# A change to a kernel

A Trainium2 kernel in raw Bass. Each change is traced through the code before it is run; then its result is given, and at the end why.

## The inputs

From the reference program:

~~~python
D_MODEL = 2048
BATCH = 1
SEQ = 256
DEPTH = 1
DEC_BATCH = 1
DEC_SEQ = 64
PAST_LEN = 256
CHUNK = 64
N_HEADS = 8
QK_NOPE = 128
ROPE_DIM = 64
V_DIM = 128
Q_LORA = 512
KV_LORA = 512
ATTN_W = N_HEADS * V_DIM
CONV_CH = D_MODEL - ATTN_W
D_MIX = ATTN_W + CONV_CH
CONV_W = 3
D_IN = Q_LORA + KV_LORA + ROPE_DIM + 3 * CONV_CH
IN_SPLITS = (Q_LORA, Q_LORA + KV_LORA, Q_LORA + KV_LORA + ROPE_DIM,
             Q_LORA + KV_LORA + ROPE_DIM + CONV_CH, Q_LORA + KV_LORA + ROPE_DIM + 2 * CONV_CH)
N_GROUPS = 4
EXPERTS_PER_GROUP = 8
N_EXPERTS = N_GROUPS * EXPERTS_PER_GROUP
TOP_K = 2
D_FF_EXPERT = 512
MOE_BLOCK = 128
QBLK = 128
ROPE_THETA = 10000.0
EPS = 1e-6
ATTN_SCALE = (QK_NOPE + ROPE_DIM) ** -0.5
kernel_name = 'hymba_mla_shortconv_hiermoe_stream_step'
~~~

The reference program's inputs, by name, type and shape:

~~~text
x_prompt: float32 [1, 256, 2048]
x_sample: float32 [1, 64, 2048]
cache_kv_latent: float32 [1, 1, 256, 512]
cache_k_rope: float32 [1, 1, 256, 64]
state_conv: float32 [1, 1, 2, 1024]
norm_mix: float32 [1, 2048]
w_in: float32 [1, 2048, 4160]
norm_q: float32 [1, 512]
w_uq: float32 [1, 512, 1536]
norm_kv: float32 [1, 512]
w_uk: float32 [1, 512, 8, 128]
w_uv: float32 [1, 512, 8, 128]
conv_w: float32 [1, 3, 1024]
norm_attn_out: float32 [1, 1024]
norm_conv_out: float32 [1, 1024]
w_o: float32 [1, 2048, 2048]
norm_ffn: float32 [1, 2048]
w_router_group: float32 [1, 2048, 4]
b_router_group: float32 [1, 4]
w_router_expert: float32 [1, 2048, 4, 8]
b_router_expert: float32 [1, 4, 8]
w_gate: float32 [1, 32, 2048, 512]
w_up: float32 [1, 32, 2048, 512]
w_down: float32 [1, 32, 512, 2048]
norm_final: float32 [2048]
~~~

## The kernel

This version passes the check below. Parts that the changes do not touch are left out, as marked.

~~~python
from contextlib import ExitStack
import concourse.bass as bass
from concourse import mybir
F32 = mybir.dt.float32
F32R = mybir.dt.float32r
I32 = mybir.dt.int32
U32 = mybir.dt.uint32
ALU = mybir.AluOpType
ACT = mybir.ActivationFunctionType
AX = mybir.AxisListType.X
P = 128
D = 2048
# ... lines 13 to 22 left out
KC = D // P
# ... lines 24 to 26 left out
NE = G * EPG
FF = 512
B = 32
MAXB = -(-T // B)
EPS = 1e-6
SCALE = float(QKD) ** -0.5
SLOTS = 6
SLOT = 4096
# ... lines 35 to 40 left out
C_FOLD, C_THR, C_IOTA, C_COS = 640, 704, 704 + MAXB, 704 + MAXB + P
# ... lines 42 to 59 left out
def psum_jobs():
    jobs = [("par", "act")]
    jobs += [(f"xt{c}", "dve") for c in range(KC)]
# ... lines 63 to 91 left out
def trunk_layer_kernel(nc: bass.Bass, a):
# ... lines 93 to 95 left out
    for name, engine in jobs:
# ... lines 97 to 112 left out
    with ExitStack() as ctx:
# ... lines 114 to 118 left out
        ring = sb("ring", [P, SLOTS, SLOT])
        assert nc.sbuf_base == ring_at + 4 * SLOTS * SLOT
        hreg = sb("hreg", [P, 3 * D])
        r2 = sb("r2", [P, 3 * D])
        assert nc.sbuf_base == ring_at + 4 * (SLOTS * SLOT + 6 * D)
        parts_at = ring_at + 4 * SPLIT_SLOTS * SLOT
        hreg_at = ring_at + 4 * SLOTS * SLOT
        w_hi = nc.alloc_sbuf_tensor_at("w_hi", [P, 2, KC, P], F32R, offset=parts_at)
        w_lo = nc.alloc_sbuf_tensor_at("w_lo", [P, 2, KC, P], F32R, offset=parts_at + 4 * 2 * KC * P)
        xT_lo = nc.alloc_sbuf_tensor_at("xT_lo", [P, KC, T], F32R, offset=hreg_at)
        xT_hi = nc.alloc_sbuf_tensor_at("xT_hi", [P, KC, T], F32R, offset=hreg_at + 4 * 3 * D)
        mix = sb("mix", [P, KC, T])
        assert nc.sbuf_base == ring_at + 4 * (SLOTS * SLOT + 6 * D + KC * T)
# ... lines 132 to 139 left out
        tables = sb("tables", [1, 4, NE], I32)
# ... lines 141 to 144 left out
        mix_at = hreg_at + 4 * 6 * D
        o_hi = nc.alloc_sbuf_tensor_at("o_hi", [P, 4, 2, 512], F32R, offset=parts_at)
        o_lo = nc.alloc_sbuf_tensor_at("o_lo", [P, 4, 2, 512], F32R, offset=parts_at + 4 * SLOT)
        m_hi = nc.alloc_sbuf_tensor_at("m_hi", [P, KC, SEQ], F32R, offset=parts_at - 4 * SLOT)
        m_lo = nc.alloc_sbuf_tensor_at("m_lo", [P, KC, T], F32R, offset=mix_at)
        spare_at = parts_at - 4 * SLOT
        half_slot = 4 * SLOT // 2
        r2_at, ckv_at = hreg_at + 4 * 3 * D, mix_at + 4 * KC * T
# ... lines 153 to 169 left out
        xnorm = [mflat[:, 0:D], mflat[:, D:2 * D], work[:, 1408:1408 + D]]
# ... lines 171 to 181 left out
        rot_b = mix[:, KC - 1, :]
# ... lines 183 to 202 left out
        xn = r2[:, :].rearrange("p (i c q) -> p i c q", i=3, c=KC)
        wr = krt[:, 0:KC * 36].rearrange("p (c e) -> p c e", c=KC)
        brow = const[:, C_ALL - 36:C_ALL]
        gain = ckv[:, :, :].rearrange("p c t -> p (c t)")[:, 0:D]
# ... lines 207 to 230 left out
        cmp = work[:, w0 + 576:w0 + 576 + NE * (MAXB - 1)].rearrange("p (e j) -> p e j", e=NE)
        w0 += 576 + NE * (MAXB - 1)
# ... lines 233 to 236 left out
        gate_b = nc.alloc_sbuf_tensor_at("gate_b", [P, 2 * SLOT], F32, offset=mix_at)
        b_end = 2 * SLOT - KC * T - LC * KEYS
        gain_last = ring[:, 0, 0:D]
        gain_third = ring[:, 0, D:D + 1024].rearrange("p (j q) -> p j q", j=2)
        third_out = work[:, 0:1024].rearrange("p (j q) -> p j q", j=2)
        third = ps[:, THIRD_BANK:THIRD_BANK + 2, :]
        xg = cq[:, :, :].rearrange("p c t -> p (c t)")[:, b_end:b_end + 512].rearrange("p (c j s) -> p c j s", c=4, j=4)
# ... lines 244 to 253 left out
        hTs = work[:, 3536:3536 + MAXB * 4 * B].rearrange("p (b q) -> p b q", b=MAXB)
        hT = work[:, 4816:4816 + 4 * B]
# ... lines 256 to 259 left out
        slot_full = [sem(f"slot_full{i}") for i in range(SLOTS)]
# ... lines 261 to 277 left out
        s_xagain, s_router, s_gffn, s_gfin = sem("s_xagain"), sem("s_router"), sem("s_gffn"), sem("s_gfin")
# ... lines 279 to 284 left out
        gate_b_full, down_last = sem("gate_b_full"), [sem(f"down_last{c}") for c in range(1, 4)]
# ... lines 286 to 288 left out
        gate_done, up_done, down_done = sem("gate_done"), sem("up_done"), sem("down_done")
# ... lines 290 to 306 left out
        def claim(pe, name):
            before = before_of[name]
            if before is not None:
                engine = dict(jobs)[before]
                pe.wait_ge(drained[engine], drain_count[before])
# ... lines 312 to 314 left out
        def expert_count(s):
            return 16 + 32 * sum(1 for k in range(W_END) if slot_of_item(k) == s) - 16 * (s == 0)
        def wslot(n):
            return ring[:, slot_of_item(n), :]
        def w_raw(u, half):
            _, n, col, width = splits[u]
            w = wslot(n)[:, 0:KC * (256 if width == P else width)].rearrange("p (c n) -> p c n", c=KC)
# ... lines 322 to 335 left out
        def phase1_weights():
            def cols(n, first, count, last):
                v = wslot(n)[:, 0:KC * count].rearrange("p (c n) -> p c n", c=KC)
                return n, [(v[:, k:k + 8, :], w_in[:, k:k + 8, first:first + count]) for k in (0, 8)], last
            for m in range(2):
                yield cols(W_CQ + m, 256 * m, 256, f"cq{2 * m + 1}")
            for m in range(2):
                yield cols(W_KV + m, QL + 256 * m, 256, f"ckv{2 * m + 1}")
            yield cols(W_KR, QL + KL, ROPE, "kr")
            base = QL + KL + ROPE
            for j in range(NCH // 2):
                for k, (first, job) in enumerate(((base + CH, "C"), (base + 2 * CH, "h"), (base, "B"))):
                    yield cols(W_CONV + 3 * j + k, first + 256 * j, 256, f"{job}{2 * j + 1}")
            v = wslot(W_UV).rearrange("p (c n) -> p c n", c=LC)
            yield W_UV, [(v[:, k:k + 2, :], w_uv[:, k:k + 2, :]) for k in (0, 2)], "V4_1"
            for p in range(H // 2):
                s = wslot(W_PAIR + p)
                yield W_PAIR + p, [
                    (s[:, 0:1536].rearrange("p (c n) -> p c n", c=LC), w_uq[:, :, 2 * QKD * p:2 * QKD * (p + 1)]),
                    (s[:, 1536:2560].rearrange("p (c n) -> p c n", c=LC), w_uk[:, :, 256 * p:256 * (p + 1)]),
                ], f"K{2 * p + 1}_1"
            for n in range(4):
                for half in range(2):
                    v = wslot(W_O + 2 * n + half).rearrange("p (c n) -> p c n", c=8)
                    k0 = 8 * (1 - half)
                    yield W_O + 2 * n + half, [
                        (v[:, k:k + 4, :], w_o[:, k0 + k:k0 + k + 4, 512 * n:512 * n + 512]) for k in (0, 4)
                    ], (f"half{n}" if half == 0 else f"wo{n}_2")
        w1 = list(phase1_weights())
        assert [n for n, _, _ in w1] == list(range(W_END))
        def rows_of(m, w):
            return w.rearrange("(p c) n -> p (c n)", c=KC if m < 2 else 4)
        def late_loads(sp):
            sp.wait_ge(psum_full, full(f"K{H - 1}_1"))
            sp.dma_start(gain, a["norm_ffn"].to_broadcast([P, D])).then_inc(s_gffn, 16)
            sp.wait_ge(psum_full, full(f"PV{H - 1}"))
            sp.wait_ge(s_stage, 64)
            sp.wait_ge(ssq_full, 4)
            for i, (t0, tn) in enumerate(TILES):
                sp.dma_start(xtile[0:tn, i, :], x_src[i]).then_inc(s_xagain, 16)
            sp.dma_start(wr[:, :, 0:G], a["w_router_group"][0].rearrange("(c p) e -> p c e", p=P)).then_inc(s_router, 16)
            sp.dma_start(wr[:, :, G:G + NE],
                         a["w_router_expert"][0].rearrange("(c p) g e -> p c (g e)", p=P)).then_inc(s_router, 16)
            sp.dma_start(brow[:, 0:G], a["b_router_group"].to_broadcast([P, G])).then_inc(s_router, 16)
            sp.dma_start(brow[:, G:G + NE],
                         a["b_router_expert"].rearrange("a g e -> a (g e)").to_broadcast([P, NE])).then_inc(s_router, 16)
        used_by = {n: last for n, _, last in w1}
        item_before = {}
        holder = {s: None for s in range(SLOTS)}
        for n in range(W_END):
            item_before[n] = holder[slot_of_item(n)]
            holder[slot_of_item(n)] = n
        def wait_slot_free(sp, last):
            if last in split_index:
                sp.wait_ge(w_lo_ready, 2 * split_index[last] + 2)
            elif last.startswith("half"):
# ... lines 392 to 397 stand in the diff
            for i, (t0, tn) in enumerate(TILES):
                sp.dma_start(xnorm[i][0:tn, :], x_src[i]).then_inc(s_x[i], 16)
            for n, parts, _ in w1:
                if item_before[n] is not None:
                    wait_slot_free(sp, used_by[item_before[n]])
                for half, (dst, src) in enumerate(parts):
                    sp.dma_start(dst, src).then_inc(first_half if n == half == 0 else slot_full[slot_of_item(n)], 16)
                if n == W_CQ:
                    sp.dma_start(const[:, P:C_ALL], a["const"][:, P:C_ALL]).then_inc(s_const, 16)
                if n == W_O + 2:
                    late_loads(sp)
            for i in (2, 0, 1, 3, 4, 5):
                wait_slot_free(sp, used_by[holder[i]] if i < SPLIT_SLOTS - 1 else "wo3_2")
                src = rows_of(i // 2, a[("w_gate", "w_up", "w_down")[i // 2]][0, 0])
                sp.dma_start(ring[:, i, :], src[:, SLOT * (i % 2):SLOT * (i % 2 + 1)]).then_inc(slot_full[i], 16)
            sp.wait_ge(hg_ready, 12)
            sp.dma_start(gate_b[:, :], rows_of(0, a["w_gate"][0, 1])).then_inc(gate_b_full, 16)
# ... lines 415 to 455 stand in the diff
            sp.wait_ge(fin_ready, 3)
            for k in range(2):
                out = a["y_sample"][0].rearrange("t (j k q) -> t k j q", k=2, q=512)[:, k]
                sp.dma_start(out, third_out[64 * k:64 * k + 64]).then_inc(s_final, 16)
            sp.wait_ge(s_final, 64)
            sp.wait_ge(s_out, 64)
            sp.wait_ge(s_stage, 64)
        @block.gpsimd
        def _(pool):
            pool.dma_start(par_rows[P_CO:P_CO + 8, :], a["norm_conv_out"].rearrange("a (c p) -> (a c) p", p=P)).then_inc(s_par_pool, 16)
            pool.dma_start(par_rows[P_CONV:P_CONV + 24, :],
                           a["conv_w"][0].rearrange("j (c p) -> (j c) p", p=P)).then_inc(s_par_pool, 16)
            pool.dma_start(par_rows[P_ST:P_ST + 16, :],
                           a["state_conv"][0, 0].rearrange("j (c p) -> (j c) p", p=P)).then_inc(s_par_pool, 16)
            pool.wait_ge(s_x[2], 16)
            pool.dma_start(cstage, a["cache_kv_latent"][0, 0].rearrange("(i p) l -> p i l", p=P)).then_inc(s_cache, 16)
            for k in range(2):
                pool.dma_start(ckrstage[:, :, ROPE * k:ROPE * (k + 1)],
                               a["cache_k_rope"][0, 0].rearrange("(i p) r -> p i r", p=P)).then_inc(s_cache, 16)
            steps = [0]
            for which, (squares, last) in enumerate(((sq_q, "cq3"), (sq_kv, "ckv3"))):
                pool.wait_ge(drained["act"], drain_count[last])
                for m in range(1, LC):
                    ins = pool.tensor_tensor(squares[:, 0, :], squares[:, 0, :], squares[:, m, :], ALU.add)
                    if m < LC - 1:
                        steps[0] += 1
                        ins.then_inc(pool_step, 1)
                        pool.wait_ge(pool_step, steps[0])
                ins.then_inc(sq_summed, 1)
            pool.wait_ge(drained["act"], drain_count["okr"])
            pool.dma_start(a["kv_prompt"][0, 0].rearrange("(i p) l -> p i l", p=P), okv[:, 0:2, :]).then_inc(s_out, 16)
            pool.dma_start(a["kv_sample"][0, 0], okv[0:64, 2, :]).then_inc(s_out, 16)
            pool.dma_start(a["kr_prompt"][0, 0].rearrange("(i p) r -> p i r", p=P), okr[:, 0:2, :]).then_inc(s_out, 16)
            pool.dma_start(a["kr_sample"][0, 0], okr[0:64, 2, :]).then_inc(s_out, 16)
            def running_sum(acc, count, ready, summed):
                for c in range(count):
                    ready(c)
                    src = sq[:, c % 2, :]
                    if c:
                        pool.wait_ge(summed, c)
                        ins = pool.tensor_tensor(acc, acc, src, ALU.add)
                    else:
                        ins = pool.tensor_copy(acc, src)
                    ins.then_inc(summed, 1)
            running_sum(acc_conv, NCH, lambda c: pool.wait_ge(conv_squared, c + 1), conv_summed)
            pool.wait_ge(drained["act"], drain_count["ulast"])
            for s, name in enumerate(("conv_prompt", "conv_sample")):
                for k in range(2):
                    r = 2 * s + k
                    pool.dma_start(a[name][0, 0, k:k + 1].rearrange("a (c p) -> (a c) p", p=P),
                                   hreg[8 * r:8 * r + 8, 5120:5120 + P]).then_inc(s_stage, 16)
            running_sum(acc_att, H, lambda h: pool.wait_ge(drained["act"], drain_count[f"PV{h}"]), heads_summed)
            pool.wait_ge(down_last[2], 17)
            pool.dma_start(gain_last, a["norm_final"].rearrange("(a d) -> a d", a=1).to_broadcast([P, D])).then_inc(s_gfin, 16)
            for k in range(2):
                src = a["norm_final"].rearrange("(a j k q) -> a k j q", a=1, k=2, q=512)[:, k]
                pool.dma_start(gain_third[64 * k:64 * k + 64], src.to_broadcast([64, 2, 512])).then_inc(s_gfin, 16)
        @block.tensor
        def _(pe):
            def wait_weights(n):
                pe.wait_ge(slot_full[slot_of_item(n)], slot_count(n))
            pe.wait_ge(s_ident, 16)
            pe.wait_ge(s_par, 16 * 5)
            pe.wait_ge(s_par_pool, 16 * 3)
            pe.transpose(claim(pe, "par")[:, 0:P_ALL], par_rows, ident[0:P_ALL, 0:P_ALL]).then_inc(psum_full, 1)
            def token_tile_T(c, i):
                t0, tn = TILES[i]
                return pe.transpose(bank(f"xt{c}")[:, t0:t0 + tn], xnorm[i][0:tn, P * c:P * (c + 1)], ident[0:tn, 0:tn])
            for i in range(2):
                pe.wait_ge(x_scaled, i + 1)
                for c in range(RB):
                    if i == 0:
                        claim(pe, f"xt{c}")
                    token_tile_T(c, i)
            pe.wait_ge(x_scaled, 3)
            for c in range(KC):
                if c >= RB:
                    claim(pe, f"xt{c}")
                    token_tile_T(c, 0)
                    token_tile_T(c, 1)
                token_tile_T(c, 2).then_inc(psum_full, 1)
            def project(name):
                b = claim(pe, name)
                u = split_index[name]
                width = splits[u][3]
                for c in range(KC):
                    if c % 8 == 0:
                        pe.wait_ge(w_lo_ready, 2 * u + 1 + c // 8)
                    if u == 0:
                        pe.wait_ge(drained["dve"], drain_count[f"xt{c}"])
                    hi, lo = w_hi[:, u % 2, c, 0:width], w_lo[:, u % 2, c, 0:width]
                    out = b[0:width, 0:T]
                    pe.matmul(out, hi, xT_hi[:, c, :], start=c == 0, stop=False)
                    pe.matmul(out, hi, xT_lo[:, c, :], start=False, stop=False)
                    last = pe.matmul(out, lo, xT_hi[:, c, :], start=False, stop=c == KC - 1)
                last.then_inc(psum_full, 1)
            def sum_squares(summed, count, src, bank):
                pe.wait_ge(summed, count)
                pe.matmul(ps[:, bank, 0:T], ones[:, :], src, start=True, stop=True).then_inc(ssq_full, 1)
            for m in range(LC):
                project(f"cq{m}")
            for m in range(LC):
                project(f"ckv{m}")
                if m == 1:
                    pe.wait_ge(s_ones, 2)
                    sum_squares(sq_summed, 1, sq_q[:, 0, :], SSQ_BANK)
            project("kr")
            pe.wait_ge(s_cache, 48)
            for i in range(2):
                b = claim(pe, f"cc{i}")
                for c in range(LC):
                    last = pe.transpose(b[:, P * c:P * (c + 1)], cstage[:, i, P * c:P * (c + 1)], ident)
# ... lines 568 to 684 left out
            def output_pair(n, half, j0):
# ... lines 686 to 690 left out
                for j in (j0, j0 + 1):
                    c = 8 * (1 - half) + j
                    first, final = half == 0 and j == 0, half == 1 and j == 7
                    for i in range(2):
                        rows = slice(P * i, P * (i + 1))
                        hi, lo = o_hi[:, v % 4, j % 2, :], o_lo[:, v % 4, j % 2, :]
                        pe.matmul(b[i], m_hi[:, c, rows], hi, start=first, stop=False)
# ... lines 698 to 747 left out
                    last = pe.transpose(b[:, c * tn:(c + 1) * tn], xtile[0:tn, i, f:f + P], ident[0:tn, 0:tn])
                last.then_inc(psum_full, 1)
            def router_logits(n, i):
                tn = TILES[i][1]
                pe.wait_ge(drained["act"], drain_count[f"rt{n}_{i}"])
                for c in range(4):
                    last = pe.matmul(ps[0:tn, ACC_BANK, 36 * i:36 * i + 36], rtb[(3 * n + i) % 2][:, c, 0:tn], wr[:, 4 * n + c, :],
                                     start=n == 0 and i == 0 and c == 0, stop=n == 3 and c == 3, skip_group_check=True)
                last.then_inc(logits_full, 1)
            def router(n):
                router_transpose(n, 0)
                router_transpose(n, 1)
                router_logits(n, 0)
                router_transpose(n, 2)
                router_logits(n, 1)
                router_logits(n, 2)
            for n in range(4):
                output(n)
                if n == 0:
                    pe.wait_ge(rooted, 2)
                else:
                    if n == 1:
                        pe.wait_ge(wr_scaled, 1)
                    router(n - 1)
            router(3)
            def keep_clock(count, b):
                for _ in range(count):
                    pe.matmul(ps[:, b, :], ident, const[:, 0:512], start=True, stop=True)
            keep_clock(4, SSQ_BANK)
            pe.wait_ge(hot_ready, 1)
            tri = const[:, C_TRI:C_TRI + P]
            b = ps[:, SSQ_BANK, :]
            pe.matmul(b[:, 0:32], tri, hot2[:, 0, :], start=True, stop=True)
            pe.matmul(b[:, 32:64], ones[:, :], hot2[:, 0, :], start=True, stop=False)
            pe.matmul(b[:, 32:64], tri, hot2[:, 1, :], start=False, stop=True)
            pe.matmul(b[0:64, 64:96], ones[:, 0:64], hot2[:, 0, :], start=True, stop=False)
            pe.matmul(b[0:64, 64:96], ones[:, 0:64], hot2[:, 1, :], start=False, stop=False)
            pe.matmul(b[0:64, 64:96], tri[0:64, 0:64], hot2[0:64, 2, :], start=False, stop=True).then_inc(route_pe, 1)
            for i, (t0, tn) in enumerate(TILES):
                last = pe.matmul(ps[:, ACC_BANK, 0:NE], ones[0:tn, :], hot2[0:tn, i, :], start=i == 0, stop=i == 2)
            last.then_inc(route_pe, 1)
            def gather(pk, bank, signal):
                for i, (t0, tn) in enumerate(TILES):
                    for j in range(4):
                        last = pe.matmul(ps[B * j:B * (j + 1), bank, :], pk[0:tn, i, :],
                                         xn[0:tn, i, 4 * j:4 * j + 4, :].rearrange("t c q -> t (c q)"), start=i == 0, stop=i == 2)
                last.then_inc(signal, 1)
            def gathered_T(src, bank, signal):
                for c in range(4):
                    last = pe.transpose(ps[:, bank, P * c:P * (c + 1)], src[:, P * c:P * (c + 1)], ident)
                last.then_inc(signal, 1)
            def gates_T(src, signal):
# ... lines 800 to 819 stand in the diff
                return last
            def fold(m):
                for c in range(4):
# ... lines 823 to 835 stand in the diff
                return last
            def combine(it):
                def result(i, n, u):
                    pe.matmul(ps[:, COMB_BANKS[u], :], gT[B * n:B * (n + 1), P * i:P * (i + 1)], yb[B * n:B * (n + 1), :],
                              start=True, stop=True).then_inc(comb_full, 1)
                for u in range(6):
                    result(u // 4, u % 4, u)
                for n in range(4):
                    rows = slice(64 * (n % 2), 64 * (n % 2) + 64)
                    last = pe.matmul(ps[rows, THIRD_BANK + n // 2, :], gT[B * n:B * (n + 1), SEQ:T], yb[B * n:B * (n + 1), :],
                                     start=False, stop=True, skip_group_check=True)
                last.then_inc(third_full, 1)
# ... lines 848 to 862 stand in the diff
                    pe.wait_ge(h_copied, it * 2 + 1)
                    pe.wait_ge(hT_ready, it + 1)
                    fold(0).then_inc(folded, 1)
# ... lines 866 to 877 stand in the diff
                    pe.wait_ge(hT_ready, after + 1)
                    pe.wait_ge(comb_added, it * 8 + 4)
# ... lines 880 to 886 stand in the diff
                    pe.wait_ge(comb_added, it * 8 + 8)
                    combine(it)
            for c in range(3):
                pe.sem_inc(down_last[c], 1)
            keep_clock(3, 5)
            pe.wait_ge(pick_ready, 1)
            gather(pickr, 0, gathered)
            pe.wait_ge(g_copied, 1)
            gathered_T(gsb, 1, transposed)
            pe.wait_ge(routed, 2)
# ... lines 897 to 905 stand in the diff
            pe.wait_ge(comb_added, total * 8 + 3)
            pe.wait_ge(fin_squared, 1)
            pe.matmul(ps[:, 4, 0:1], const[:, C_DUP:C_DUP + P], xss[:, 2:3], start=True, stop=True).then_inc(third_summed, 1)
        @block.scalar
        def _(act):
            def drain(name, ins):
                ins.then_inc(drained["act"], 1)
            act.dma_start(ident, a["const"][:, C_ID:C_ID + P]).then_inc(s_ident, 16)
            loads = ((P_MIX, a["norm_mix"], 16), (P_Q, a["norm_q"], 4), (P_KV, a["norm_kv"], 4),
                     (P_AO, a["norm_attn_out"], 8), (P_FFN, a["norm_ffn"], 16))
            for first, src, n in loads:
                act.dma_start(par_rows[first:first + n, :], src.rearrange("a (c p) -> (a c) p", p=P)).then_inc(s_par, 16)
            act.wait_ge(s_ones, 2)
            act.activation(small[:, 63:64], eps_col, ACT.Sqrt)
            for i, (t0, tn) in enumerate(TILES):
                act.wait_ge(s_x[i], 16)
                act.activation(hreg[0:tn, 0:D], xnorm[i][0:tn, :], ACT.Square, accum_out=xss[0:tn, i:i + 1]).then_inc(x_squared, 1)
                act.wait_ge(x_squared, i + 1)
                act.activation(xsd[0:tn, i:i + 1], xss[0:tn, i:i + 1], ACT.Sqrt, bias=eps_col[0:tn, :], scale=1.0 / D).then_inc(x_rooted, 1)
            act.wait_ge(psum_full, full("par"))
            drain("par", act.copy(par[:, :], bank("par")[:, 0:P_ALL]))
            def split_hi(u, halves=(0, 1)):
                if u >= len(splits):
                    return
                _, n, _, width = splits[u]
                if u == 0 and halves == (0,):
                    act.wait_ge(first_half, 16)
                else:
                    act.wait_ge(slot_full[slot_of_item(n)], slot_count(n))
                if u >= 2:
                    act.wait_ge(psum_full, full(splits[u - 2][0]))
                for half in halves:
                    act.copy(w_hi[:, u % 2, 8 * half:8 * half + 8, 0:width], w_raw(u, half)).then_inc(w_hi_ready, 1)
            for c in range(KC):
                if c == 4:
                    split_hi(0, (0,))
                if c == 10:
                    split_hi(0, (1,))
                act.wait_ge(psum_full, full(f"xt{c}"))
                act.activation(xT_hi[:, c, :], bank(f"xt{c}")[:, 0:T], ACT.Copy, scale=par[:, P_MIX + c:P_MIX + c + 1]).then_inc(xT_hi_ready, 1)
            split_hi(1)
            def root_of(which, src, width):
                act.activation(rs, src, ACT.Sqrt, bias=eps_col[:, :], scale=1.0 / width).then_inc(rooted, 1)
            def latent(name, dst, sqd):
                for m in range(LC):
                    split_hi(split_index[f"{name}{m}"] + 2)
                    if name == "ckv" and m == 3:
                        act.wait_ge(ssq_full, 1)
                        root_of("q", ps[:, SSQ_BANK, 0:T], QL)
                    act.wait_ge(psum_full, full(f"{name}{m}"))
                    act.copy(dst[:, m, 0:T], bank(f"{name}{m}")[:, 0:T])
                    drain("", act.activation(sqd[:, m, :], bank(f"{name}{m}")[:, 0:T], ACT.Square))
# ... lines 958 to 972 left out
            def values_hi(first, end):
                act.wait_ge(slot_full[slot_of_item(W_UV)], slot_count(W_UV))
                act.wait_ge(w_lo_ready, 2 * split_index[f"h{NCH - 1}"] + 2)
                for c in range(first, end):
                    act.copy(wv_hi[:, c, :], wv_raw[:, c, :]).then_inc(wv_hi_ready, 1)
            def queries_hi(p):
                act.wait_ge(slot_full[slot_of_item(W_PAIR + p)], slot_count(W_PAIR + p))
# ... lines 980 to 1035 left out
            def exps(h):
# ... lines 1037 to 1041 left out
                def e(out, src, r0, rn, col):
                    return act.activation(out, src, ACT.Exp, bias=nb_[i][r0:r0 + rn, col:col + 1], scale=SCALE,
# ... lines 1044 to 1060 left out
            def w_o_hi(first, end):
                for v in range(first, end):
                    act.wait_ge(slot_full[slot_of_item(W_O + v // 4)], slot_count(W_O + v // 4))
# ... lines 1064 to 1118 left out
            act.activation(hsd, hsum, ACT.Sqrt, bias=eps_col[:, :], scale=1.0 / D).then_inc(route_act, 1)
# ... lines 1120 to 1123 left out
            def copy_gathered(dst, bank, src_full, value, signal):
                act.wait_ge(src_full, value)
                act.copy(dst, ps[:, bank, :]).then_inc(signal, 1)
            def copy_xT(dst, bank, src_full, value, signal):
                act.wait_ge(src_full, value)
                act.copy(dst.rearrange("p c j s -> p (c j s)"), ps[:, bank, :]).then_inc(signal, 1)
            def copy_half(m, bank, signal):
                act.copy(hsb[m].rearrange("p c q -> p q c"), ps[:, bank, :].rearrange("p (q c) -> p q c", c=4)).then_inc(signal, 1)
            def silu(signal):
                act.activation(sil, ps[:, 3, 0:256].rearrange("p (c m s) -> p c m s", c=4, m=2)[:, :, 0, :], ACT.Silu).then_inc(signal, 1)
            copy_gathered(gsb, 0, gathered, 1, g_copied)
            copy_xT(xg, 1, transposed, 1, xg_ready)
            act.wait_ge(routed, 2)
            with act.Fori(0, NE) as e:
                first = act.value_load(tables[0:1, 0, bass.ds(e, 1)], min_val=0, max_val=NE + 20)
                count = act.value_load(tables[0:1, 1, bass.ds(e, 1)], min_val=1, max_val=MAXB)
                with act.Fori(0, count) as k:
                    it = first + k
                    act.wait_ge(gate_done, it + 1)
# ... lines 1143 to 1146 left out
                    act.wait_ge(up_done, it + 1)
                    copy_xT(xg, 1, transposed, it + 2, xg_ready)
                    copy_half(1, 4, h_copied)
                after = first + count
                with act.Fori(0, count) as k:
                    it = first + k
                    act.wait_ge(hT_ready, after + 1)
                    act.copy(hT, hTs[:, bass.ds(k, 1), :].rearrange("p b q -> p (b q)")).then_inc(h_picked, 1)
                    act.wait_ge(gt_full, it + 1)
                    act.copy(gT, ps[:, 0, 0:T]).then_inc(gt_copied, 1)
                    act.wait_ge(down_done, it + 1)
                    act.copy(yb, ps[:, 4, :]).then_inc(y_copied, 1)
            before = act.value_load(tables[0:1, 0, NE - 1:NE], min_val=0, max_val=NE + 20)
            count = act.value_load(tables[0:1, 1, NE - 1:NE], min_val=1, max_val=MAXB)
            total = before + count
# ... lines 1162 to 1164 left out
            for i in range(2):
                act.wait_ge(comb_added, total * 8 + 4 * (i + 1))
                act.activation(r2[:, D * (i + 1):D * (i + 2)], xtile[:, i, :], ACT.Square, accum_out=xss[:, i:i + 1]).then_inc(fin_squared, 1)
                act.wait_ge(fin_squared, i + 2)
                act.activation(xsd[:, i:i + 1], xss[:, i:i + 1], ACT.Sqrt, bias=eps_col, scale=1.0 / D).then_inc(fin_rooted, 1)
            act.wait_ge(third_summed, 1)
            act.activation(xsd[:, 2:3], ps[:, 4, 0:1], ACT.Sqrt, bias=eps_col, scale=1.0 / D).then_inc(fin_rooted, 1)
        @block.vector
        def _(dve):
# ... lines 1174 to 1206 left out
            for c in range(KC):
# ... lines 1208 to 1214 left out
            def scale_chunks(which, chunks, gains):
                dve.wait_ge(rooted, which)
                link(dve.reciprocal(rs, rs))
                for m, dst in enumerate(chunks):
                    dve.scalar_tensor_tensor(dst, dst, par[:, gains + m:gains + m + 1], rs, ALU.mult, ALU.mult).then_inc(normed, 1)
# ... lines 1220 to 1257 left out
            def values_lo(first, end):
                for c in range(first, end):
# ... lines 1260 to 1312 left out
            def mix_low(v):
                c = (v + NCH) % KC
                dve.wait_ge(m_hi_ready, v + 1)
                dve.tensor_tensor(m_lo[:, c, 0:SEQ], mix[:, c, 0:SEQ], m_hi[:, c, :].bitcast(F32), ALU.subtract).then_inc(m_lo_ready, 1)
            def w_o_low(first, end):
                for v in range(first, end):
                    dve.wait_ge(o_hi_ready, v + 1)
                    dve.tensor_tensor(o_lo[:, v % 4], o_raw(v), o_hi[:, v % 4].bitcast(F32), ALU.subtract).then_inc(o_lo_ready, 1)
            def maxima(h):
# ... lines 1322 to 1324 left out
                for out, src in ((mx[i][0:64, 0:1], a_[0:64, 0:64]), (mx[i][64:128, 0:1], a_[64:128, 0:128]),
                                 (mx[i][0:64, 1:2], a_[0:64, 128:320]), (mx[i][64:128, 1:2], a_[64:128, 128:384])):
                    dve.tensor_reduce(out, src, AX, ALU.max)
# ... lines 1328 to 1366 left out
            for n in range(4):
                f = slice(512 * n, 512 * n + 512)
                if n == 1:
                    dve.wait_ge(s_router, 64)
                    dve.tensor_tensor(wr, wr, par[:, P_FFN:P_FFN + KC].unsqueeze(2).to_broadcast([P, KC, G + NE]), ALU.mult).then_inc(wr_scaled, 1)
                w_o_low(8 * n + (3 if n else 8), min(8 * n + 11, 32))
                for i, (t0, tn) in enumerate(TILES):
# ... lines 1374 to 1382 left out
                    dve.tensor_tensor(xn[0:tn, i, :, 32 * n:32 * n + 32].rearrange("t c q -> t q c"),
                                      h.rearrange("t (q c) -> t q c", c=KC), gain[0:tn, f].rearrange("t (q c) -> t q c", c=KC),
                                      ALU.mult).then_inc(hg_ready, 1)
            dve.tensor_scalar(tables[0:1, 2, :], const[0:1, C_IOTA:C_IOTA + NE], float(NE - 1), 16.0, ALU.is_equal, ALU.mult)
# ... lines 1387 to 1392 left out
            for i, (t0, tn) in enumerate(TILES):
                b = ps[0:tn, ACC_BANK, 36 * i:36 * i + 36]
                for dst, c0, cn in ((lg, 0, G), (le, G, NE)):
                    last = dve.scalar_tensor_tensor(dst[0:tn, i, 0:cn], b[:, c0:c0 + cn], hrs[0:tn, i:i + 1],
# ... lines 1397 to 1404 left out
            dve.tensor_tensor(gx, lg[:, :, 0:G], m8[:, :, 0:1].to_broadcast([P, 3, G]), ALU.subtract).then_inc(route_in, 1)
            link(dve.tensor_copy(gidx, i8[:, 0, :, 0]))
            iota = const[:, C_IOTA:C_IOTA + NE]
            link(dve.tensor_tensor(ghot, iota[:, 0:G].unsqueeze(1).to_broadcast([P, 3, G]),
                                   gidx.unsqueeze(2).to_broadcast([P, 3, G]), ALU.is_equal))
            gsel = prod_flat[:, 0:96].rearrange("p (i g e) -> p i g e", i=3, g=G)
            link(dve.tensor_tensor(gsel, le.rearrange("p i (g e) -> p i g e", g=G),
                                   ghot.unsqueeze(3).to_broadcast([P, 3, G, EPG]), ALU.mult))
# ... lines 1413 to 1421 left out
            link(dve.scalar_tensor_tensor(eid, gidx.unsqueeze(2).to_broadcast([P, 3, 2]), float(EPG), eidx, ALU.mult, ALU.add))
            link(dve.tensor_tensor(hot, iota.unsqueeze(1).unsqueeze(1).to_broadcast([P, 3, 2, NE]),
                                   eid.unsqueeze(3).to_broadcast([P, 3, 2, NE]), ALU.is_equal))
# ... lines 1425 to 1437 left out
            link(dve.tensor_tensor(prod, hot, slot_of.unsqueeze(2).to_broadcast([P, 3, 2, NE]), ALU.mult))
            link(dve.tensor_reduce(rank, prod, AX, ALU.add))
            link(dve.scalar_tensor_tensor(place, eid, float(B), rank, ALU.mult, ALU.add))
            def matches(link, where, eq):
                link(dve.tensor_tensor(eq, const[:, C_IOTA:C_IOTA + B].unsqueeze(1).unsqueeze(1).to_broadcast([P, 3, 2, B]),
                                       where.unsqueeze(3).to_broadcast([P, 3, 2, B]), ALU.is_equal))
            def pick_tokens(link, eq, pick, pickr, signal):
                link(dve.tensor_tensor(pick, eq[:, :, 0, :], eq[:, :, 1, :], ALU.add))
                dve.tensor_tensor(pickr, pick, hrs.unsqueeze(2).to_broadcast([P, 3, B]), ALU.mult).then_inc(signal, 1)
            def pick_gates(link, eq, gpick, signal):
                link(dve.tensor_tensor(eq, eq, gate.unsqueeze(3).to_broadcast([P, 3, 2, B]), ALU.mult))
                g = [eq[:, :, k, :].unsqueeze(2).to_broadcast([P, 3, 4, B]) for k in range(2)]
                dve.tensor_tensor(gpick.rearrange("p i (r s) -> p i r s", r=4), g[0], g[1], ALU.add).then_inc(signal, 1)
# ... lines 1451 to 1455 left out
            def times_up(out, signal):
                dve.tensor_tensor(out, sil, ps[:, 3, 0:256].rearrange("p (c m s) -> p c m s", c=4, m=2)[:, :, 1, :],
                                  ALU.mult).then_inc(signal, 1)
# ... lines 1459 to 1461 left out
            link(dve.tensor_tensor(cmp, ps[:, ACC_BANK, 0:NE].unsqueeze(2).to_broadcast([P, NE, MAXB - 1]),
                                   const[:, C_THR:C_THR + MAXB - 1].unsqueeze(1).to_broadcast([P, NE, MAXB - 1]), ALU.is_gt))
# ... lines 1464 to 1466 left out
            dve.tensor_tensor(tables[0:1, 0, :], xexcl[0:1, :], iota[0:1, :], ALU.add).then_inc(routed, 1)
            dve.tensor_scalar(tables[0:1, 1, :], extra[0:1, :], 1.0, None, ALU.add).then_inc(routed, 1)
            dve.sem_inc(hT_ready, 1)
            dve.sem_inc(comb_added, 8)
            link(dve.tensor_tensor(prod, hot, xexcl.unsqueeze(1).unsqueeze(1).to_broadcast([P, 3, 2, NE]), ALU.mult))
# ... lines 1472 to 1481 left out
            with dve.Fori(0, NE) as e:
                first = dve.value_load(tables[0:1, 0, bass.ds(e, 1)], min_val=0, max_val=NE + 20)
                count = dve.value_load(tables[0:1, 1, bass.ds(e, 1)], min_val=1, max_val=MAXB)
                with dve.Fori(0, count) as k:
                    it = first + k
# ... lines 1487 to 1493 left out
                    times_up(hTs[:, bass.ds(k, 1), :].rearrange("p b (c s) -> p (b c) s", c=4), hT_ready)
# ... lines 1495 to 1499 left out
                with dve.Fori(0, count) as k:
                    it = first + k
# ... lines 1502 to 1512 left out
            dve.wait_ge(s_gfin, 48)
            for i in range(3):
                dve.wait_ge(fin_rooted, i + 1)
                link(dve.reciprocal(xrs[:, i:i + 1], xsd[:, i:i + 1]))
                if i < 2:
                    dve.scalar_tensor_tensor(xtile[:, i, :], xtile[:, i, :], xrs[:, i:i + 1], gain_last, ALU.mult, ALU.mult).then_inc(fin_ready, 1)
                else:
                    dve.scalar_tensor_tensor(third_out, third, xrs[:, 2:3], gain_third, ALU.mult, ALU.mult).then_inc(fin_ready, 1)
def shape_constants():
# ... lines 1522 to 1538 left out
    c[:, C_THR:C_THR + MAXB - 1] = B * np.arange(1, MAXB)
# ... lines 1540 to 1544 left out
_INS = ["x_prompt", "x_sample", "cache_kv_latent", "cache_k_rope", "state_conv", "norm_mix", "w_in", "norm_q",
        "w_uq", "norm_kv", "w_uk", "w_uv", "conv_w", "norm_attn_out", "norm_conv_out", "w_o", "norm_ffn",
        "w_router_group", "b_router_group", "w_router_expert", "b_router_expert", "w_gate", "w_up", "w_down",
        "norm_final"]
_OUTS = {
    "y_prompt": (1, SEQ, D), "y_sample": (1, DEC, D),
# ... lines 1551 to 1567 left out
~~~

## The check

Each version is built for the chip and then run in the instruction-level simulator with its race detector on. The run must end, and the outputs must be finite and agree with the reference within bounds. A version can fail by a data race, a semaphore race, a deadlock, NaN or inf, wrong values, a read of memory that it has not written, or a refusal by the build. The simulator fills memory that was never written with NaN and refuses most reads of bytes that still belong to an earlier tile.

## Change 1, to the kernel above

~~~diff
--- before.py
+++ after.py
@@ -392,6 +392,9 @@
                 sp.wait_ge(wo_half_used, int(last[4:]) + 1)
             else:
                 sp.wait_ge(psum_full, full(last))
+        def buffer(i):
+            return gate_b[:, :] if i == 3 else ring[:, 2 * i:2 * i + 2, :].rearrange("p s n -> p (s n)")
+        buffer_full = [slot_full[0], slot_full[2], slot_full[4], gate_b_full]
         block = ctx.enter_context(nc.Block())
         @block.sync
         def _(sp):
@@ -415,41 +418,25 @@
             sp.wait_ge(routed, 2)
             def expert_rows(name, m, e):
                 return rows_of(m, a[name][0, bass.ds(e, 1)].rearrange("a b c -> (a b) c"))
-            def load_gate(e, before, dst, signal):
-                sp.wait_ge(gate_done, before)
-                sp.dma_start(dst, expert_rows("w_gate", 0, e)).then_inc(signal, 16)
-            def load_up(e, before):
-                sp.wait_ge(up_done, before)
-                sp.dma_start(ring[:, 2:4, :].rearrange("p s n -> p (s n)"), expert_rows("w_up", 1, e)).then_inc(slot_full[2], 16)
-            def load_down(e, before):
-                sp.wait_ge(down_done, before)
-                sp.dma_start(ring[:, 4:6, :].rearrange("p s n -> p (s n)"), expert_rows("w_down", 2, e)).then_inc(slot_full[4], 16)
+            def load_next(e, r, before):
+                sp.wait_ge((gate_done, up_done, down_done)[r % 3], before)
+                m = (r + 4) % 3
+                sp.dma_start(buffer(r % 4), expert_rows(("w_gate", "w_up", "w_down")[m], m, e + (r + 4) // 3)).then_inc(buffer_full[r % 4], 16)
             def blocks_before(e):
                 return sp.value_load(tables[0:1, 0, bass.ds(e, 1)], min_val=1, max_val=NE + 20)
-            gate_a = ring[:, 0:2, :].rearrange("p s n -> p (s n)")
-            with sp.Fori(1, NE - 3, 2) as e:
-                before = blocks_before(e)
-                load_gate(e + 1, before, gate_a, slot_full[0])
-                load_up(e, before)
-                load_down(e, before)
-                before = blocks_before(e + 1)
-                load_gate(e + 2, before, gate_b[:, :], gate_b_full)
-                load_up(e + 1, before)
-                load_down(e + 1, before)
-            before = blocks_before(NE - 3)
-            load_gate(NE - 2, before, gate_a, slot_full[0])
-            load_up(NE - 3, before)
-            load_down(NE - 3, before)
-            before = blocks_before(NE - 2)
-            load_up(NE - 2, before)
-            load_down(NE - 2, before)
-            load_gate(NE - 1, before, gate_b[:, :], gate_b_full)
-            before = blocks_before(NE - 1)
-            load_up(NE - 1, before)
-            sp.wait_ge(down_done, before)
+            with sp.Fori(0, NE - 7, 4) as e:
+                for r in range(12):
+                    if r % 3 == 0:
+                        before = blocks_before(e + (r // 3 + 1))
+                    load_next(e, r, before)
+            for r in range(7):
+                if r % 3 == 0:
+                    before = blocks_before(NE - 4 + r // 3 + 1)
+                load_next(NE - 4, r, before)
+            sp.wait_ge(up_done, before)
             for c in range(4):
-                sp.dma_start(ring[:, 4 + c // 2, D * (c % 2):D * (c % 2 + 1)],
-                             rows_of(2, a["w_down"][0, NE - 1])[:, D * c:D * (c + 1)]).then_inc(down_last[c - 1] if c else slot_full[4], 16)
+                sp.dma_start(buffer(3)[:, D * c:D * (c + 1)],
+                             rows_of(2, a["w_down"][0, NE - 1])[:, D * c:D * (c + 1)]).then_inc(down_last[c - 1] if c else buffer_full[3], 16)
             for i, (t0, tn) in enumerate(TILES[0:2]):
                 sp.wait_ge(fin_ready, i + 1)
                 sp.dma_start(a["y_prompt"][0][t0:t0 + tn, :], xtile[:, i, :]).then_inc(s_final, 16)
@@ -800,20 +787,13 @@
                 for i, (t0, tn) in enumerate(TILES):
                     last = pe.transpose(ps[:, 0, t0:t0 + tn], src[0:tn, i, :], ident[0:tn, 0:tn])
                 last.then_inc(signal, 1)
-            def gate_full(e, odd):
-                if odd:
-                    pe.wait_ge(gate_b_full, e * 8 + 8)
-                else:
-                    pe.wait_ge(slot_full[0], e * 8 + expert_count(0))
-                    pe.wait_ge(slot_full[1], expert_count(1))
-            def matrix_full(m, e):
-                pe.wait_ge(slot_full[2 * m], e * 16 + expert_count(2 * m))
-                pe.wait_ge(slot_full[2 * m + 1], expert_count(2 * m + 1))
-            def gate_or_up(x, m, odd, bank):
-                if m == 0 and odd:
-                    w = gate_b[:, :].rearrange("p (c n) -> p c n", c=KC)
-                else:
-                    w = ring[:, 2 * m:2 * m + 2, :].rearrange("p s (c n) -> p (s c) n", c=8)
+            def matrix_full(e, n):
+                i = n % 4
+                pe.wait_ge(buffer_full[i], e * 12 + 16 * (n // 4) + (16 if i == 3 else expert_count(2 * i)))
+                if i < 3:
+                    pe.wait_ge(slot_full[2 * i + 1], expert_count(2 * i + 1))
+            def gate_or_up(x, n, bank):
+                w = buffer(n % 4).rearrange("p (c n) -> p c n", c=KC)
                 for k in range(KC):
                     r = B * (k % 4)
                     last = pe.matmul(ps[r:r + B, bank, :], x[:, k % 4, k // 4, :], w[:, k, :], start=k < 4, stop=k >= KC - 4)
@@ -823,13 +803,13 @@
                     last = pe.matmul(ps[:, 3, 64 * c + B * m:64 * c + B * m + B], hsb[m][:, c, :], const[:, C_FOLD:C_FOLD + B],
                                      start=True, stop=True)
                 return last
-            def down(h, e, tail):
-                w = ring[:, 4:6, :].rearrange("p s (c n) -> p (s c) n", c=2)
+            def down(h, e, n, tail):
+                w = buffer(n % 4).rearrange("p (c n) -> p c n", c=4)
                 for c in range(4):
-                    if c:
+                    if c == 0:
+                        matrix_full(e, n)
+                    elif n == 11:
                         pe.wait_ge(down_last[c - 1], tail)
-                    else:
-                        matrix_full(2, e)
                     for j in range(4):
                         last = pe.matmul(ps[B * j:B * (j + 1), 4, :], h[:, B * c:B * (c + 1)], w[:, c, 512 * j:512 * j + 512],
                                          start=c == 0, stop=c == 3)
@@ -848,15 +828,15 @@
                 for u in range(6, 8):
                     pe.wait_ge(comb_added, it * 8 + 8 + (u - 5))
                     result(1, u % 4, u)
-            def expert(e, odd):
-                first = pe.value_load(tables[0:1, 0, bass.ds(e, 1)], min_val=0, max_val=NE + 20)
-                count = pe.value_load(tables[0:1, 1, bass.ds(e, 1)], min_val=1, max_val=MAXB)
+            def expert(e, x):
+                first = pe.value_load(tables[0:1, 0, bass.ds(e + x, 1)], min_val=0, max_val=NE + 20)
+                count = pe.value_load(tables[0:1, 1, bass.ds(e + x, 1)], min_val=1, max_val=MAXB)
                 with pe.Fori(0, count) as k:
                     it = first + k
                     pe.wait_ge(xg_ready, it + 1)
                     pe.wait_ge(comb_added, first * 8 + 5)
-                    gate_full(e, odd)
-                    gate_or_up(xg, 0, odd, 2).then_inc(gate_done, 1)
+                    matrix_full(e, 3 * x)
+                    gate_or_up(xg, 3 * x, 2).then_inc(gate_done, 1)
                     pe.wait_ge(comb_added, first * 8 + 6)
                     pe.wait_ge(pick_ready, it + 2)
                     gather(pickr, 0, gathered)
@@ -866,12 +846,12 @@
                     pe.wait_ge(g_copied, it + 2)
                     pe.wait_ge(comb_added, first * 8 + 8)
                     gathered_T(gsb, 1, transposed)
-                    matrix_full(1, e)
-                    gate_or_up(xg, 1, odd, 4).then_inc(up_done, 1)
+                    matrix_full(e, 3 * x + 1)
+                    gate_or_up(xg, 3 * x + 1, 4).then_inc(up_done, 1)
                     pe.wait_ge(h_copied, it * 2 + 2)
                     pe.wait_ge(silu_ready, it + 1)
                     fold(1).then_inc(folded, 1)
-                tail = pe.value_load(tables[0:1, 2, bass.ds(e, 1)], min_val=0, max_val=16)
+                tail = pe.value_load(tables[0:1, 2, bass.ds(e + x, 1)], min_val=0, max_val=16) if x == 3 else 0
                 after = first + count
                 with pe.Fori(0, count) as k:
                     it = first + k
@@ -880,7 +860,7 @@
                     pe.wait_ge(gates_ready, it + 1)
                     gates_T(gpick, gt_full)
                     pe.wait_ge(h_picked, it + 1)
-                    down(hT, e, tail + 1).then_inc(down_done, 1)
+                    down(hT, e, 3 * x + 2, tail + 1).then_inc(down_done, 1)
                     pe.wait_ge(xg_ready, after + 1)
                     pe.wait_ge(gt_copied, it + 1)
                     pe.wait_ge(y_copied, it + 1)
@@ -897,9 +877,9 @@
             for n in range(4):
                 pe.matmul(ps[64 * (n % 2):64 * (n % 2) + 64, THIRD_BANK + n // 2, :], ident[0:64, 0:64], xtile[0:64, 2, 512 * n:512 * n + 512],
                           start=True, stop=True)
-            with pe.Fori(0, NE - 1, 2) as e:
-                expert(e, False)
-                expert(e + 1, True)
+            with pe.Fori(0, NE - 3, 4) as e:
+                for x in range(4):
+                    expert(e, x)
             before = pe.value_load(tables[0:1, 0, NE - 1:NE], min_val=0, max_val=NE + 20)
             count = pe.value_load(tables[0:1, 1, NE - 1:NE], min_val=1, max_val=MAXB)
             total = before + count
~~~

### Trace

1. Hunks in order.
 - `buffer(i)` and `buffer_full`: buffers 0, 1, 2 are ring slots 0-1, 2-3, 4-5; buffer 3 is `gate_b`. Semaphores are `slot_full[0]`, `[2]`, `[4]`, `gate_b_full`.
 - Sync queue: `load_gate/load_up/load_down` give way to `load_next(e, r, before)`, a `Fori(0, NE - 7, 4)`, a seven-load tail, and a four-piece last `w_down` load into `buffer(3)` after `up_done`.
 - PE: `matrix_full(e, n)` and `gate_or_up(x, n, bank)` select buffer `n % 4`.
 - `down(h, e, n, tail)`: buffer `n % 4`; `down_last` is waited on only for `n == 11`.
 - `expert(e, x)`: tables read at `e + x`; gate `3x`, up `3x + 1`, down `3x + 2`; `tail` is loaded only for `x == 3`.
 - PE outer loop: step 4, four experts per trip.

2. Numbering. Matrix N = 3*expert + m sits in buffer N % 4. Before the loop, slots 0-1, 2-3, 4-5 receive gate, up and down of expert 0 (N = 0, 1, 2), and `gate_b` receives `a["w_gate"][0, 1]` (N = 3). Does the rotation begin consistently? Yes: N = 0..3 are in buffers 0..3.

3. Loads. NE = 32 (`D_FF_EXPERT` program: 4 groups of 8). `Fori(0, 25, 4)` gives e = 0, 4, ..., 24, seven trips.
 - First trip: r = 0 waits `gate_done >= first[1]` and loads m = 1, expert 1 (N = 4) into buffer 0. r = 1 waits `up_done`, m = 2, expert 1 (N = 5), buffer 1. r = 2 waits `down_done`, m = 0, expert 2 (N = 6), buffer 2. r = 3 takes first[2], waits `gate_done` for expert 1, loads N = 7 into buffer 3.
 - Middle, e = 12, r = 11: waits `down_done >= first[16]` (N = 47), loads m = 0, expert 17 (N = 51), buffer 3.
 - Last, e = 24, r = 11: N = 83 is freed and gate 29 (N = 87) is loaded.
 - Tail, base 28, r = 0..6: N = 84..90 freed, N = 88..94 loaded; the last is m = 1, expert 31. The highest table index is 31.
 - Final pieces: N = 95, down 31, buffer 3, previous occupant N = 91, which is up of expert 30. The wait is `up_done >= first[31]`, with `before` last set at r = 6. That covers N = 91 for all its blocks.
 Each load into a buffer follows the last read of that buffer's own occupant.

4. Do the full counts agree? `matrix_full` waits for e*12 + 16*(n // 4) + base. N // 4 with N = 3e + n and e a multiple of 4 is 3e/4 + n // 4, and 16 times this is 12e + 16*(n // 4). The base is `expert_count(2i)`, which already includes the first expert load, or 16 for `gate_b`. For N = 95: 336 + 32 + 16 = 384, and `gate_b` gets 24 increments of 16 (23 whole loads and the first piece). Slots 1, 3, 5 keep their fixed count, since only their initial load signals there. The counts match. Two loads on one semaphore are never in flight together, because N + 8 is issued after N + 4 was consumed.

5. Does the tail value still work? Table row 2 is 16 only at NE - 1. For x == 3 with e = 0..24, the wait is `down_last >= 1`, met by `pe.sem_inc(down_last[c], 1)`. For e = 28 it is 17, needing that 1 and the DMA's full 16. Other experts never reach the wait, since n is 2, 5 or 8, and their down matrix arrives as one DMA under `matrix_full`.

6. Layouts. Gate and up rows are p (c n) with c = 16, n = 512; 16 * 512 = 8192 columns in both ring pair and `gate_b`. Down is c = 4, n = 2048, again 8192. Pieces D*c to D*(c+1) in `buffer(3)` match `w[:, c, :]`. All are SBUF operands of PE in F32, as before; no space is added.

7. Can the queue and PE block each other? PE needs N after consuming N - 4 and all earlier work; SP waits in ascending N. Gate and up alternate inside the k loop: for expert 1, N = 3 and N = 4 are needed together, and N = 4 depends only on gate 0 being finished. For expert 31, N = 93 and 94 depend on N = 89 and 90, both earlier. Down 31 depends on up 30. No cycle appears.

8. Who else writes these buffers? The unchanged pool block ends with `pool.wait_ge(down_last[2], 17)` and then `pool.dma_start(gain_last, ...)`, with `gain_last = ring[:, 0, 0:D]` and `gain_third = ring[:, 0, D:D + 1024]`. Those bytes are the first 3072 columns of slot 0, hence of buffer 0. What occupies buffer 0 last? The largest N up to 95 with N % 4 == 0 is 92 = 3*30 + 2, the down matrix of expert 30. N = 96 does not exist, so no load waits for N = 92 to be consumed.

9. What does 17 on `down_last[2]` now imply? That piece is issued after `sp.wait_ge(up_done, before)` with first[31], so expert 30's gate and up matmuls are complete. Earlier SP waits add `down_done >= first[30]` (r = 5, N = 89), which covers down only through expert 29. In the old code the same piece followed `sp.wait_ge(down_done, before)` for expert 30, and slot 0 held gate 30, so 17 ordered the gain loads after every read.

10. Does another edge close it? PE runs the down loop of expert 30 after its up loop: `down(hT, e, 8, ...)` reads `buffer(0)`, w[:, 0] being columns 0..2047 and w[:, 1] columns 2048..4095. Both overlap the gain destinations. The extra unit in `down_last[2]` comes from PE before the expert loop. The pool's earlier waits, those on conv, heads and drains among them, are all before the experts. No `down_done`, `comb_added` or `y_copied` wait stands before the gain DMAs. Nothing orders the reads of N = 92 before the pool's write. The 1 MiB pieces may take longer than the down matmuls, but that is timing rather than a dependency, and the Trainium skill's DMA page gives only completion semaphores as ordering.

11. The other late aliases: `gate_b` reuse for N = 95 is closed by step 3, and slots 2-5 get no later writer in printed lines. The final reads of `gain_last` wait `s_gfin`, which orders them only after the write.

12. Weighing: rotation, counts, tails and progress all close. The open item is the pool's write of slot 0 against PE's reads of expert 30's down weights, unordered for any routing. A race detector following dependencies should report it; if timing were adverse the values would also be wrong, but the race is met first. The forecast is a data race.

Verdict before the run: it fails with a data race (chance of passing: 5 in 100).

### Result

The version failed with a data race.

~~~text
RaceCondition: Single-core race (core 0)
WRITE(ring) without proper synchronization with prior op READ(ring) which is PE instruction #5606, but this WRITE is only synchronized with PE instructions through #5598. The current op is SDMA packets on SWDGE queue 0 (qPoolDynamic) engines 0,1,2,3,4,5,6,7,8,9,10,11,12,13,14,15 (#14 on engine 0).
Prior Instruction I-4287 :  PE Matmult wait:S[slot_full1]>=304 out=[dt.float32@ps_set+2048:[[4096, 32], [1, 512]]] in=[dt.float32@ring_set:[[24576, 128], [1, 512]], dt.float32@work_set+4816:[[4960, 128], [1, 32]]] start_tensor_calc=True stop_tensor_calc=False tile_size=(128, 32) tile_position=(0, 0) 
Current Instruction I-450 :  PL DMACopy wait:S[down_last3]>=17 out=[dt.float32@ring_set:[[24576, 128], [1, 2048]]] in=[dt.float32@in_norm_final_set:[[0, 128], [1, 2048]]] queue=qPoolDynamic mode=Copy oob_is_err=True cce_op=AluOpType.bypass single_packet=False ant_dge_precooked=False  update:S[s_gfin]+=16
~~~

## Trying a fix

Step 10 found it: PE #5606 is the first matmul of `down`, its weights at ring column 0 and `hT` at work column 4816; the unsafe write is `gain_last`, released by `down_last3` at 17. The last piece must again follow expert 30's `down_done`.

~~~diff
--- before.py
+++ after.py
@@ -436,4 +436,6 @@
             sp.wait_ge(up_done, before)
             for c in range(4):
+                if c == 3:
+                    sp.wait_ge(down_done, before)
                 sp.dma_start(buffer(3)[:, D * c:D * (c + 1)],
                              rows_of(2, a["w_down"][0, NE - 1])[:, D * c:D * (c + 1)]).then_inc(down_last[c - 1] if c else buffer_full[3], 16)
~~~

`before` is first[31], so the fourth piece, and with it 17 on `down_last[2]`, follows every read of N = 92; the gain loads, `gain_third` included, inherit that order. Three pieces still go out after `up_done`. No cycle arises, since expert 30 needs only N = 90 to 92, all issued earlier, and no count changes. A second fault hidden behind the first remains the main risk. Chance of passing: 88 in 100.

The patched version passed the check.

The run confirms that this order clears the reported race and that the check passes; the patched version was not run on a chip. It cures the fault with more order than needed: the fourth piece gives up its overlap with expert 30's down matmuls, though its own bytes in `gate_b` need only `up_done`. "must again follow" is too strong, since a wait for `down_done` at first[31] on the pool queue, which was not run, would order the gain loads in the same way.

## Why change 1 failed

A write must be ordered after the earlier reads of its bytes; between PE and a DMA on the pool queue that order has to come through semaphores, directly or along a chain of waits. Before the change one `down_done` wait held back the last load, and the gain loads inherited it.

A chip could meet the same fault: the architecture page of the Trainium skill says that the engines run in parallel and synchronize only through semaphores, so norm gains could replace down weights. Whether timing exposes it was not run.

The trace in hindsight. The forecast of a data race was right. Steps 8 to 10 decided it and hold. Recounted: seven trips, loads 88 to 94 in the tail, 336 + 32 + 16 = 384 with 24 increments on `gate_b_full`, and `down_done >= first[30]` at r = 5 all hold. The result settles the question in step 10, whether another edge orders the write: none does. The patched version passes with the rotation and counts untouched and one wait added to the final load, which supports the conclusions of steps 3 to 7 in the simulator only. One clause of step 5 is false: expert 0's down matrix arrives as two DMAs, into slots 4 and 5; `matrix_full` waits for both, so the conclusion of that step stands. The trace named no second fault, and the run showed none.

To carry over. When a change rotates buffers or swaps the wait before a load, find each buffer's last occupant, and check that every other writer to those bytes, including one on another queue that relied on that load's semaphore, is still ordered after its last read.
